# A change to a kernel

A Trainium2 kernel in raw Bass. Each change is traced through the code before it is run; then its result is given, and at the end why.

## The inputs

From the reference program:

~~~python
D_MODEL = 1024
BATCH = 1
SEQ = 512
DEPTH = 2
DEC_BATCH = 8
DEC_SEQ = 1
PAST_LEN = 4096
PAGE_SIZE = 128
N_EVEN = (DEPTH + 1) // 2
N_ODD = DEPTH // 2
POOL_WINDOWS = (2, 4, 8, 16)
POOL_GROUPS = len(POOL_WINDOWS)
POOL_WIDTH = D_MODEL // 2
POOL_GW = POOL_WIDTH // POOL_GROUPS
POOL_BUF = max(POOL_WINDOWS) - 1
MLSTM_HEADS = 4
MLSTM_WIDTH = D_MODEL // 2
MLSTM_HEAD_DIM = MLSTM_WIDTH // MLSTM_HEADS
MLSTM_CHUNK = 128
MIX_WIDTH = POOL_WIDTH + MLSTM_WIDTH
IN_AB = POOL_WIDTH + 4 * MLSTM_WIDTH + 2 * MLSTM_HEADS
S5_GROUP_WIDTH = 16
S5_GROUPS = D_MODEL // S5_GROUP_WIDTH
S5_STATE = 64
S5_CHUNK = 128
S5_DT_MIN = 1e-3
S5_DT_MAX = 1e-1
MOE_GROUPS = 4
MOE_EXPERTS_PER_GROUP = 8
MOE_EXPERTS = MOE_GROUPS * MOE_EXPERTS_PER_GROUP
MOE_TOP_K = 2
MOE_HIDDEN = 256
RMS_EPS = 1e-6
kernel_name = 'hybrid_pool_mlstm_s5_hmoe_step'
~~~

The reference program's inputs, by name, type and shape:

~~~text
x_prompt: float32 [1, 512, 1024]
x_sample: float32 [8, 1, 1024]
state_pool: float32 [1, 8, 15, 512]
state_mlstm_c: float32 [1, 8, 4, 128, 128]
state_mlstm_n: float32 [1, 8, 4, 128]
state_mlstm_m: float32 [1, 8, 4]
state_s5_re: float32 [1, 8, 64, 64]
state_s5_im: float32 [1, 8, 64, 64]
norm_mix: float32 [2, 1024]
norm_ffn: float32 [2, 1024]
norm_final: float32 [1024]
w_in_ab: float32 [1, 1024, 2568]
b_gates: float32 [1, 8]
pool_w: float32 [1, 4, 128, 128]
pool_scale: float32 [1, 512]
w_out_ab: float32 [1, 1024, 1024]
s5_lam_re: float32 [1, 64, 64]
s5_lam_im: float32 [1, 64, 64]
s5_log_step: float32 [1, 64]
s5_b_re: float32 [1, 64, 64, 16]
s5_b_im: float32 [1, 64, 64, 16]
s5_c_re: float32 [1, 64, 16, 64]
s5_c_im: float32 [1, 64, 16, 64]
s5_d: float32 [1, 1024]
w_glu: float32 [1, 1024, 2048]
moe_w_group: float32 [2, 1024, 4]
moe_b_group: float32 [2, 4]
moe_w_expert: float32 [2, 1024, 32]
moe_b_expert: float32 [2, 32]
moe_w_gate: float32 [2, 32, 1024, 256]
moe_w_up: float32 [2, 32, 1024, 256]
moe_w_down: float32 [2, 32, 256, 1024]
~~~

## The kernel

This version passes the check below. Parts that the changes do not touch are left out, as marked.

~~~python
from contextlib import ExitStack
from math import pi
import numpy as np
import concourse.bass as bass
from concourse import mybir
F32 = mybir.dt.float32
I32 = mybir.dt.int32
ALU = mybir.AluOpType
ACT = mybir.ActivationFunctionType
AX = mybir.AxisListType.X
P = 128
D = 1024
KC = D // P
# ... lines 14 to 21 left out
PAIRS = GU // 2
# ... lines 23 to 27 left out
E = 32
CAP = 64
ROUNDS = -(-NT // CAP)
# ... lines 31 to 37 left out
for _name, _n in [("ident", P), ("before", P), ("ones", P), ("causal", P), ("window", 4 * NS),
                  ("iota", P), ("eio", E), ("reve", E), ("revg", 4), ("tokid", 5), ("valid", 5),
                  ("half", 1), ("ramp", 4 * CW), ("head", 4 * P), ("last", P), ("diag", CW)]:
# ... lines 41 to 43 left out
def constants():
# ... lines 45 to 58 left out
    put("iota", np.tile(np.arange(CAP, dtype=np.float32), (P, 2)))
# ... lines 60 to 66 left out
    put("half", (p[:, None] >= CAP).astype(np.float32) - 2.0)
# ... lines 68 to 74 left out
    put("last", np.tile((E - 2) * CAP + np.arange(P, dtype=np.float32), (P, 1)))
    put("diag", (p[:, None] % CW == t[None, :]).astype(np.float32))
    return c
X_AT = 0
CONST_AT = X_AT + 5 * D
GB_AT = CONST_AT + CONSTS + CONSTS % 2
# ... lines 81 to 146 left out
def bass_hybrid_step(nc, T):
    ctx = ExitStack()
    with ctx:
        sems = {}
        def sem(name):
            if name not in sems:
                sems[name] = ctx.enter_context(nc.semaphore(name))
            return sems[name]
# ... lines 155 to 159 left out
        ps = ctx.enter_context(nc.psum_tensor("ps", [P, 8, 512], F32))
# ... lines 161 to 174 left out
        def spread(a, n):
            a = a.unsqueeze(len(a.shape))
            return a.broadcast_to(tuple(a.shape[:-1]) + (n,))
        def spread_mid(a, n):
            a = a.unsqueeze(1)
            return a.broadcast_to((a.shape[0], n) + tuple(a.shape[2:]))
        ident, before, ones, causal = const("ident"), const("before"), const("ones"), const("causal")
        X = place(X_AT, 5, D)
        GB = place(GB_AT, D)
# ... lines 184 to 191 left out
        ss, var, root, rstd = small(5), small(5), small(5), small(5)
# ... lines 193 to 200 left out
        both = small(E)
# ... lines 202 to 213 left out
        GK = small(2, KC)
# ... lines 215 to 218 left out
        def slot(*name):
            s = ring.slot(*name)
            return ps[:, 2 * s:2 * s + 2, :]
# ... lines 222 to 262 left out
        XT = [place(A + 14336 + 512 * b, 4, P) for b in range(2)]
# ... lines 264 to 270 left out
        HB = place(A + 27872, 5, D)
# ... lines 272 to 295 left out
        TMQ = place(A + 13824, 4, NCH)
# ... lines 297 to 330 left out
        def pick_slot(t):
            b, at = ((2, 256), (2, 384), (3, 256), (3, 384), (4, 384))[t]
            return ps[:, b, at:at + P]
        def last_slot(t):
            b = (0, 2, 6, 4, 0)[t]
            return ps[:, b:b + 2, :]
        @block.sync
        def _(sp):
            def load(dst, src, name):
                sp.dma_start(dst, src).then_inc(sem(name), 16)
            load(place(CONST_AT, CONSTS), T["const"], "consts")
            for i in range(TILES):
                load(X[:, i, :], T["x_prompt"][i * P:(i + 1) * P, :], f"x_in_{i}")
            sp.wait_ge(sem("cleared"), 1)
            load(X[0:NS, TILES, :], T["x_sample"], f"x_in_{TILES}")
            load(GB, T["norms"][0], "norm_in")
            load(WG8, T["w_gate8"], "w_gates_in")
            load(bg, T["b_gates"], "small_in")
            load(m0s, T["m0"], "small_in")
            load(pscale, T["pool_scale"], "small_in")
            load(GK, T["norm_ffn"], "small_in")
            for l in range(2):
                load(WR[l], T["w_router"][l], "small_in")
                load(BR[l], T["b_router"][l], "small_in")
            load(PW, T["pool_w"], "pool_in")
            load(PB, T["pool_rows"], "pool_in")
            load(n0s, T["n0"], "n0_in")
            kv = kp.rearrange("(b p) n -> p b n", p=P)
            sp.wait_ge(sem("kz_cleared"), 1)
            sp.dma_start(kv[:, :, 0:KZERO], KZ).then_inc(sem("kz_out"), 16)
            sp.dma_start(zr.rearrange("n (a b) -> (n a) b", a=P // (2 * NS)), KZ.rearrange("p k n -> p (k n)")
                         ).then_inc(sem("kz_out"), 16)
            for n in range(10):
                if n >= 2:
# ... lines 365 to 371 stand in the diff
            ring.wait_emptied(sp, "z", 3)
            sp.dma_start(T["pool_p"], UE[:, :, 528 - 15:528]).then_inc(sem("stored"), 16)
            sp.dma_start(T["pool_us"], us).then_inc(sem("stored"), 16)
            sp.wait_ge(sem("mlstm_parts"), 2)
            sp.dma_start(sdk, ks.rearrange("p h k -> p (h k)")).then_inc(sem("sd_out"), 16)
            sp.dma_start(sdd, SM[:, 0:H]).then_inc(sem("sd_out"), 16)
            sp.dma_start(sdq, qs.rearrange("p h k -> p (h k)")).then_inc(sem("sd_out"), 16)
            sp.dma_start(T["n_s"], n0s.rearrange("p h k -> p (h k)")).then_inc(sem("stored"), 16)
            sp.dma_start(T["m_s"], sden[:, 0:H]).then_inc(sem("stored"), 16)
            ring.wait_full(sp, "z", 19)
            load(WOUT, T["w_out"], "w_out_in")
            sp.wait_ge(sem("sd_out"), 48)
            ring.wait_full(sp, "pw", 3)
            load(KB, sdk.rearrange("n (h k) -> (n h) k", h=H).partition_broadcast(P), "kb_in")
            load(DB, sdd.rearrange("n h -> (n h)").partition_broadcast(P), "kb_in")
            ring.wait_full(sp, "num", TILES - 1)
            for n in range(2):
                load(BIN[n], T["s5_cb"][2 + n], "s5_in")
            load(sp_[0], T["s5_ls"], "s5_in")
            load(sp_[1], T["s5_lr"], "s5_in")
            load(sp_[2], T["s5_li"], "s5_in")
            load(DSK, T["s5_d"], "s5_in")
            sp.wait_ge(sem("mlstm_parts"), 3)
            load(KB, sdq.rearrange("n (h k) -> (n h) k", h=H).partition_broadcast(P), "kb_in")
# ... lines 396 to 400 left out
            def experts(l):
# ... lines 402 to 407 left out
                def turns(r):
                    def pair(p, half, follows):
                        n = 2 * p + E * r
                        if follows:
                            for s in range(2):
                                sp.wait_ge(sem(f"gu_done_{l}"), n + s + 1)
                                load_gate_up(2 * p + 2 + s, s)
                        for s in range(2):
                            if follows:
                                sp.wait_ge(sem(f"down_done_{l}"), n + s + 1)
                                load_down(2 * p + 2 + s, s)
                    if not isinstance(r, int):
                        sp.wait_ge(sem(f"combined_{l}"), r + 4)
                        sp.wait_ge(sem("squares"), 5 * (2 * l + 2) + 5)
                    for s in range(2):
                        load_gate_up(s, s)
                    for s in range(2):
                        load_down(s, s)
                    with sp.Fori(0, E // 4 - 1) as k:
                        pair(2 * k, 0, True)
                        pair(2 * k + 1, 1, True)
                    pair(E // 2 - 2, 0, True)
                    pair(E // 2 - 1, 1, False)
# ... lines 431 to 438 stand in the diff
                            turns(r)
                    sp.wait_ge(sem(f"rounds_done_{l}"), 1)
            sp.wait_ge(sem("x_mixed"), 1)
            for n in range(2):
                load(CIN[n], T["s5_cb"][n], "s5_in")
            experts(0)
            sp.wait_ge(sem("kz_out"), 32)
            sp.wait_ge(sem("down_done_0"), E)
            load(XK[0:NS, 0:L - 1].rearrange("p l d -> p (l d)"), zr[0:NS], "xk_in")
            load(XK[NS + NCH:UC, 1:L].rearrange("p l d -> p (l d)"), zr[NS:2 * NS], "xk_in")
            sp.wait_ge(sem("x_moe"), 1)
            load(H0R, T["s5_h0r"], "s5_in")
            load(H0I, T["s5_h0i"], "s5_in")
            for i in range(0, TILES, 2):
                sp.wait_ge(sem("h_2"), i + 1)
                regroup(sp, i)
# ... lines 455 to 461 stand in the diff
            ring.wait_full(sp, "zs", 7)
            for s in range(L // 2):
                taps(sp, s)
            sp.wait_ge(sem("states_in"), 3)
            sp.dma_start(T["s5_p"], HEND).then_inc(sem("stored"), 16)
            sp.dma_start(T["s5_sr"], SHR).then_inc(sem("stored"), 16)
            sp.dma_start(T["s5_si"], SHI).then_inc(sem("stored"), 16)
            sp.wait_ge(sem("taps_in"), 16 * L)
            ring.wait_full(sp, "y", 3)
            load(WGL[0][:, 0:4], T["w_glu"][0][:, 0:4], "w_glu_in_0")
            ring.wait_full(sp, "y", 7)
            load(WGL[0][:, 4:8], T["w_glu"][0][:, 4:8], "w_glu_in_1")
            load(WGL[1], T["w_glu"][1], "w_glu_in_2")
            sp.wait_ge(sem("x_mixed"), 2)
# ... lines 476 to 481 left out
        def _(pe):
# ... lines 483 to 491 left out
            for l in range(2):
                pe.sem_inc(sem(f"xt_done_{l}"), 4)
# ... lines 494 to 625 left out
            def router(l, main):
                def transpose(i):
# ... lines 628 to 630 left out
                    transposes(("tr", l, i), [(o[:, kc // 4, (kc % 4) * P:(kc % 4) * P + n],
                                               X[0:n, i, kc * P:(kc + 1) * P]) for kc in range(KC)])
# ... lines 633 to 650 left out
            def experts(l):
                def turns(r):
                    pe.wait_ge(sem(f"lists_{l}"), 3 * r + 1)
                    for b, what in enumerate((oh, ohw)):
                        for q in range(10):
                            mm = pe.matmul(ps[:, b, 0:E], OHR[:, q], what[q // 5][:, q % 5], start=q == 0, stop=q == 9)
# ... lines 657 to 659 left out
                    if isinstance(r, int):
                        pe.wait_ge(sem("picks_made"), l + 1)
# ... lines 662 to 664 left out
                    def tokens(p, half, s):
                        g = 2 * half + s
                        pe.wait_ge(sem(f"xg_in_{l}_{g}"), 8 * (p - half) + 128 * r + 16)
                        for b in range(4):
                            mm = pe.transpose(ps[:, s, b * P:(b + 1) * P], XG[g][:, b * P:(b + 1) * P], ident)
                        mm.then_inc(sem(f"xt_done_{l}"), 1)
                    def hidden(p, s):
                        pe.wait_ge(sem(f"act_ready_{l}"), 2 * p + E * r + s + 3)
                        pe.transpose(ps[:, 4 + s, 0:P], ACTB[s], ident).then_inc(sem(f"at_done_{l}"), 1)
                    def down(p, s):
# ... lines 675 to 677 left out
                        for f in range(2):
                            for b in range(2):
                                mm = pe.matmul(ps[CAP * b:CAP * b + CAP, 6 + s, :], AT[s][:, CAP * f:CAP * f + CAP],
                                               WD[s][:, f, 512 * b:512 * b + 512], start=f == 0, stop=f == 1)
                        mm.then_inc(sem(f"down_done_{l}"), 1)
                    def down_last(p, s):
# ... lines 684 to 686 left out
                        for f in range(2):
                            for b in range(2):
                                mm = pe.matmul(ps[CAP * s:CAP * s + CAP, 6 + b, :], AT[s][:, CAP * f:CAP * f + CAP],
                                               WD[s][:, f, 512 * b:512 * b + 512], start=f == 0, stop=f == 1)
                        mm.then_inc(sem(f"down_done_{l}"), 1)
                    def pair(p, half, follows, last=False):
                        for s in range(2):
                            pe.wait_ge(sem(f"wgu_in_{l}_{s}"), 16 * p + 256 * r + 16)
                            pe.wait_ge(sem(f"xt_ready_{l}"), 2 * p + E * r + s + 1)
                            for kc in range(KC):
                                for f in range(2):
                                    mm = pe.matmul(ps[CAP * f:CAP * f + CAP, 2 + s, 0:256],
                                                   XT[s][:, kc % 4, CAP * (kc // 4):CAP * (kc // 4) + CAP],
                                                   WGU[s][:, kc, 256 * f:256 * f + 256],
                                                   start=kc == 0, stop=kc == KC - 1)
                            mm.then_inc(sem(f"gu_done_{l}"), 1)
                        for s in range(2):
                            hidden(p, s)
                            if follows:
                                tokens(p + 1, 1 - half, s)
                            if last:
                                down_last(p, s)
                            else:
                                down(p, s)
                        if l == 0:
                            t = p + 16 * r
                            pe.wait_ge(sem("v_ready"), t + 1)
                            pe.wait_ge(sem("m_copied"), t + 1)
                            for j in range(2):
                                for ri in range(2):
                                    mm = pe.transpose(ps[:, 4 + j, P * (1 + ri):P * (2 + ri)],
                                                      (VR, VI)[ri][half][:, j].rearrange("p l c -> p (l c)"),
                                                      ident)
                            mm.then_inc(sem("m_turned"), 1)
                    for s in range(2):
                        tokens(0, 0, s)
                    with pe.Fori(0, E // 4 - 1) as k:
                        pair(2 * k, 0, True)
                        pair(2 * k + 1, 1, True)
                    pair(E // 2 - 2, 0, True)
                    pair(E // 2 - 1, 1, False, isinstance(r, int))
                    if isinstance(r, int):
                        pe.wait_ge(sem(f"y_ready_{l}"), E + 2)
                        pe.wait_ge(sem("picks_by_act"), 2 * l + 2)
                        for t in range(5):
                            if t == 3 and l == 0:
                                pe.wait_ge(sem("m_copied"), 17)
                            if t == 4:
                                pe.wait_ge(sem(f"combined_{l}"), 1)
                            m = ROWS[t]
# ... lines 737 to 746 left out
                with pe.If(n > CAP):
                    with pe.Fori(1, ROUNDS) as r:
                        with pe.If(n > r * CAP):
# ... lines 750 to 781 left out
            for q in range(8):
# ... lines 783 to 786 left out
                for j in range(4):
# ... lines 788 to 791 left out
                    for h_, g_ in ((HR, GR), (HI, GI)):
                        for b in range(2):
                            half = slice(64 * b, 64 * b + 64)
                            mm = pe.matmul(outs[b], h_[half, pr], g_[half, pr, 1:L + 1], start=False, stop=h_ is HI)
# ... lines 796 to 826 left out
        def tile_squares(act, n, i, junk):
            nc.scalar.activation(junk, X[:, i, :], ACT.Square, accum_out=ss[:, i:i + 1]).then_inc(sem("squares"), 1)
            act.wait_ge(sem("squares"), 5 * n + i + 1)
        def norm_root(act, n):
            act.wait_ge(sem("var_ready"), n + 1)
            nc.scalar.activation(root, var, ACT.Sqrt).then_inc(sem("root_ready"), 1)
        def norm_recip(dve, step, n):
            v = nc.vector
            dve.wait_ge(sem("squares"), 5 * n + 5)
            v.tensor_scalar(var, ss, 1.0 / D, EPS, ALU.mult, ALU.add).then_inc(sem("var_ready"), 1)
            dve.wait_ge(sem("root_ready"), n + 1)
            step(v.reciprocal(rstd, root))
# ... lines 839 to 845 stand in the diff
                dve.wait_ge(sem(f"h_{n}"), i + 1)
        def recut(eng, step, copy, odd):
            def u_out(q):
                take(eng, "u", q)
                give(eng, copy(U[:, 8 * q:8 * q + 8].rearrange("p (b j) n -> p b (j n)", b=2),
                               slot("u", q)[:, :, 0:4 * UC]), "u", q)
            for q in range(odd, 8, 2):
                if q >= 2:
                    ring.wait_full(eng, "u", q - 2)
                copy(XR[odd].rearrange("p (g l c) -> p l g c", g=8, l=L),
                     XK[:, :, q * P:(q + 1) * P].rearrange("p l (g c) -> p l g c", c=CW)
# ... lines 857 to 873 left out
        def store_normed(act, n, src, done):
            for i in range(5):
                act.wait_ge(sem(f"h_{n}"), i + 1)
                act.dma_start(hd[i * P:i * P + ROWS[i], :], tile_rows(src, i)).then_inc(sem(done), 16)
        @block.scalar
        def _(act):
# ... lines 880 to 883 left out
                ins.then_inc(sem("act_steps"), 1)
                act.wait_ge(sem("act_steps"), chain[0])
# ... lines 886 to 893 left out
            for i in (1, 3):
                take(act, "ht", i)
                give(act, a.copy(HT[:, :, i * P:(i + 1) * P], slot("ht", i).rearrange("p b (k n) -> p (b k) n", n=P)),
# ... lines 897 to 899 left out
            step(a.activation(er, er, ACT.Exp, scale=-1.0))
            a.activation(tr_, er, ACT.Ln, bias=1.0).then_inc(sem("gate_exps"), 1)
            def z_out(n, dst, func=ACT.Copy, scale=1.0):
                take(act, "z", n)
                give(act, a.activation(dst.rearrange("p (b n) -> p b n", b=2), slot("z", n)[:, :, 0:HALF], func,
                                       scale=scale), "z", n)
            for n in range(4):
# ... lines 907 to 910 left out
                step(a.copy(UE[:, n, CW:CW + HALF], src[:, 0, 0:HALF]))
                step(a.copy(UE[:, n, CW + HALF:CW + SEQ], src[:, 1, 0:SEQ - HALF]))
                give(act, a.copy(us[:, n], src[:, 1, SEQ - HALF:HALF]), "z", n)
            for n in range(4):
                z_out(4 + n, Zk[:, n], scale=KSCALE)
# ... lines 916 to 932 left out
            for g in range(4):
                take(act, "pw", g)
                give(act, a.activation(MIX[:, g].rearrange("p (b n) -> p b n", b=2), slot("pw", g)[:, :, 0:HALF],
                                       ACT.Copy, scale=pscale[:, g:g + 1]), "pw", g)
# ... lines 937 to 940 left out
            step(a.activation(sp_[5], sp_[3], ACT.Exp, scale=float(L)))
            step(a.activation(sp_[3], sp_[3], ACT.Exp))
            step(a.activation(sp_[6], sp_[4], ACT.Sin, scale=0.5))
            step(a.activation(sp_[4], sp_[4], ACT.Sin))
            act.sem_inc(sem("s5_by_act"), 1)
            def make_bd(q):
                step(a.copy(BD[q], before[:, 0:1].unsqueeze(1).broadcast_to((P, PAIRS, 2 * CW))))
                for g2 in range(2):
                    ins = a.copy(BD[q][64 * g2:64 * g2 + 64, :, CW * g2:CW * g2 + CW],
# ... lines 950 to 953 left out
            def router(l, before):
                n = 2 * l + 1
                for i in range(5):
                    before(i)
                    act.wait_ge(sem("x_tile"), 10 * l + i + 1)
                    tile_squares(act, n, i, place(A + 31040, D))
                    take(act, "tr", l, i)
                    m = ROWS[i]
                    give(act, a.copy(HTB[l][i % 2][:, :, 0:m],
                                     slot("tr", l, i).rearrange("p b (k n) -> p (b k) n", n=P)[:, :, 0:m]),
                         "tr", l, i)
                norm_root(act, n)
# ... lines 966 to 977 stand in the diff
                        step(a.activation(warm, ident[:, 0:1], ACT.Silu))
                        act.wait_ge(sem("picks_by_pe"), 6 * l + 1)
                        act.wait_ge(sem("picks_made"), l + 1)
# ... lines 981 to 991 stand in the diff
                        for h in range(2):
                            act.dma_start(to[:, 512 * h:512 * h + 512], YE[g][CAP * h:CAP * h + CAP]
                                          ).then_inc(sem(f"y_out_{l}_{g}"), 16)
                    def pair(p, half, follows, last=False):
                        n = 2 * p + E * r
                        for s in range(2):
# ... lines 998 to 1005 stand in the diff
                                act.sem_inc(sem(f"y_out_{l}_{2 * half + s}"), 32)
                            act.wait_ge(sem(f"down_done_{l}"), E)
                            a.activation(YL[:, 1], ps[:, 7, :], ACT.Copy, scale=WL[:, E:E + 1]
                                         ).then_inc(sem("picks_by_act"), 1)
# ... lines 1010 to 1016 stand in the diff
                    pair(E // 2 - 2, 0, True)
                    pair(E // 2 - 1, 1, False, isinstance(r, int))
                    act.sem_inc(sem("marks"), 1)
                act.wait_ge(sem("most_ready"), l + 1)
                n = act.value_load(most[0:1, l:l + 1], min_val=0, max_val=NT)
                turns(0)
                step(a.activation(warm, ident[:, 0:1], ACT.Sqrt))
                junk = place(A, D)
                for t in range(5):
                    act.wait_ge(sem(f"combined_{l}"), t + 1)
                    tile_squares(act, 2 * l + 2, t, junk)
                with act.If(n > CAP):
                    with act.Fori(1, ROUNDS) as r:
                        with act.If(n > r * CAP):
                            turns(r)
                    act.wait_ge(sem(f"rounds_done_{l}"), 1)
                    for t in range(5):
                        a.activation(junk, X[:, t, :], ACT.Square, accum_out=ss[:, t:t + 1]
# ... lines 1035 to 1045 left out
            recut(act, step, a.copy, 1)
# ... lines 1047 to 1051 left out
            def y_out(q):
                take(act, "y", q)
                step(a.copy(*y_views(q, 0)))
                give(act, a.copy(*y_views(q, 1)), "y", q)
# ... lines 1056 to 1081 left out
            for i in range(3, 5):
                a.activation(HC[:, i], X[:, i], ACT.Copy, scale=rstd[:, i:i + 1]).then_inc(sem("h_scaled"), 1)
        @block.vector
        def _(dve):
# ... lines 1086 to 1101 left out
            v.memset(X[:, TILES, :], 0.0).then_inc(sem("cleared"), 1)
# ... lines 1103 to 1112 left out
            for l in range(2):
                tt(WR[l], WR[l], spread(GK[:, l], 36), ALU.mult)
# ... lines 1115 to 1137 left out
            for g_ in range(4):
                w = 2.0 ** -(g_ + 1)
                tt(sos[:, g_], slot_flat("ws")[:, g_ * NS:(g_ + 1) * NS], us[:, g_], ALU.add)
                ins = v.scalar_tensor_tensor(DT[:, g_, SEQ:NT], sos[:, g_], w, us[:, g_], ALU.mult, ALU.subtract)
                if g_ < 3:
# ... lines 1143 to 1250 left out
            def mixed(i):
                take(dve, "wo", i)
                n = ROWS[i]
                if i == TILES:
                    sum_parts(X[0:n, i, :].rearrange("p (b n) -> p b n", b=2), False, "wo", i)
                else:
                    give(dve, v.tensor_tensor(X[0:n, i, :], X[0:n, i, :], slot_flat("wo", i)[0:n], ALU.add), "wo", i)
# ... lines 1258 to 1286 left out
            dve.sem_inc(sem("x_mixed"), 1)
            def router(l):
# ... lines 1289 to 1292 left out
                tt(LG, LG, spread(rstd, 36), ALU.mult)
# ... lines 1294 to 1342 left out
                ts(EID, EID, float(CAP), None, ALU.mult)
            def experts(l):
                def turns(r):
# ... lines 1346 to 1355 left out
                    lstep(v.scalar_tensor_tensor(QR, RK, float(CAP), QR, ALU.is_lt, ALU.mult), 12)
# ... lines 1357 to 1359 left out
                    by_pe = (E - 2) * CAP if isinstance(r, int) else E * CAP
# ... lines 1361 to 1363 left out
                    lstep(v.tensor_scalar(RK, RK, -float(CAP), None, ALU.add), 18)
                    dve.wait_ge(sem(f"list_done_{l}"), 2 * r + 1)
                    lstep(v.tensor_scalar(both, ps[:, 0, 0:E], 0.0, 4096.0, ALU.is_equal, ALU.mult), 19)
                    lstep(v.scalar_tensor_tensor(both, ps[:, 0, 0:E], 2.0, both, ALU.mult, ALU.add), 20)
                    lstep(v.tensor_scalar(idx_list[:, :], both, const("half"), None, ALU.add), 21)
                    dve.sem_inc(sem(f"lists_{l}"), 1)
                    dve.wait_ge(sem(f"list_done_{l}"), 2 * r + 2)
                    lstep(v.tensor_copy(WL[:, 0:E], ps[:, 1, 0:E]), 22)
                    dve.sem_inc(sem(f"lists_{l}"), 1)
                    if isinstance(r, int):
                        for t in range(5):
                            step(v.tensor_scalar(OHT[:, t], const("last"), CC[:, 0, t:t + 1], None, ALU.is_equal))
                            stt(OHT[:, t], const("last"), CC[:, 1, t:t + 1], OHT[:, t], ALU.is_equal, ALU.add)
                        for s in range(2):
# ... lines 1378 to 1384 stand in the diff
                            v.tensor_tensor(ACTB[s], SIL[s], ps[:, 2 + s, P:2 * P], ALU.mult
                                            ).then_inc(sem(f"act_ready_{l}"), 1)
# ... lines 1387 to 1392 stand in the diff
                            dve.wait_ge(sem(f"down_done_{l}"), E)
                            v.tensor_scalar(YL[:, 0], ps[:, 6, :], WL[:, E:E + 1], None, ALU.mult
                                            ).then_inc(sem(f"y_ready_{l}"), 2)
                        else:
                            for s in range(2):
                                dve.wait_ge(sem(f"down_done_{l}"), n + s + 1)
                                dve.wait_ge(sem(f"y_out_{l}_{2 * half + s}"), 32 * k + 256 * r + 32)
                                w = WL[:, bass.ds(2 * p + s, 1)].broadcast_to((P, 512))
                                v.tensor_tensor(YE[2 * half + s], ps[:, 6 + s, :], w, ALU.mult
                                                ).then_inc(sem(f"y_ready_{l}"), 1)
                        if l == 0:
# ... lines 1404 to 1414 stand in the diff
                            dve.wait_ge(sem("picks_by_pe"), 6 * l + t + 2)
                            dve.wait_ge(sem(f"yg_in_{l}_{t}"), 32)
                            v.tensor_tensor(X[0:m, t, :], X[0:m, t, :],
                                            last_slot(t).rearrange("p b n -> p (b n)")[0:m], ALU.add
                                            ).then_inc(sem(f"combined_{l}"), 1)
                        dve.wait_ge(sem(f"combined_{l}"), 5)
                    else:
                        for t in range(5):
                            dve.wait_ge(sem(f"yg_in_{l}_{t}"), 32 * r + 32)
                            dve.sem_inc(sem("marks"), 1)
# ... lines 1425 to 1427 left out
                with dve.If(n > CAP):
                    with dve.Fori(1, ROUNDS) as r:
                        with dve.If(n > r * CAP):
# ... lines 1431 to 1469 left out
            for half in (slice(0, PAIRS // 2), slice(PAIRS // 2, PAIRS)):
                for o, h0, x, y, op in ((HR, H0R, RR, RI, ALU.subtract), (HI, H0I, RI, RR, ALU.add)):
                    o, x, y, tc, ts_, tm = (b[:, half] for b in (o, x, y, TC, TS, TMP))
# ... lines 1473 to 1476 left out
                    step(v.tensor_copy(o[:, :, NCH:SC], h0.rearrange("p (r n) -> p r n", n=NS)[:, half]))
                dve.sem_inc(sem("states_in"), 1)
            for q, (x, y, op) in enumerate(((RR, RI, ALU.subtract), (RI, RR, ALU.add))):
                last = TMQ[:, 0, 0:PAIRS]
                tt(HEND[:, q], x[:, :, n], TC[:, :, n], ALU.mult)
                tt(last, y[:, :, n], TS[:, :, n], ALU.mult)
                tt(HEND[:, q], HEND[:, q], last, op)
# ... lines 1484 to 1489 left out
            for ch in range(2):
                for i in range(5):
# ... lines 1492 to 1505 left out
                    dve.sem_inc(sem("sig_used"), 1)
                    xs = X[0:n, i, 512 * ch:512 * ch + 512]
                    tt(xs, xs, GT[q % 2][0:n], ALU.add)
                    if ch:
                        dve.sem_inc(sem("x_tile"), 1)
                        if i >= 2:
                            logits_out(1, i - 2)
            dve.wait_ge(sem("stored"), 16 * 11)
            dve.sem_inc(sem("x_mixed"), 1)
            router(1)
# ... lines 1516 to 1522 stand in the diff
        @block.gpsimd
        def _(pool):
            g_ = nc.gpsimd
            chain = [0]
            def step(ins):
                chain[0] += 1
                ins.then_inc(sem("pool_steps"), 1)
                pool.wait_ge(sem("pool_steps"), chain[0])
            step(g_.memset(KZ, 0.0))
            step(g_.memset(KEEP, 1.0))
            step(g_.memset(KEEP.rearrange("p (c n) -> p c n", c=TILES)[:, :, 0:1], 0.0))
# ... lines 1534 to 1536 left out
            for g in range(4):
                src = UE[:, g]
                for q in range(g + 1):
                    d = 2 ** q
                    dst = TU[q % 2]
                    step(g_.tensor_tensor(dst[:, 2 * d - 1:528], src[:, 2 * d - 1:528], src[:, d - 1:528 - d], ALU.add))
                    src = dst
                other = TU[(g + 1) % 2]
                step(g_.tensor_scalar(other[:, CW:528], src[:, CW:528], 2.0 ** -(g + 1), None, ALU.mult))
                ramp = const("ramp")[:, CW * g:CW * g + CW]
                step(g_.tensor_tensor(other[:, CW:2 * CW], src[:, CW:2 * CW], ramp, ALU.mult))
                step(g_.tensor_tensor(DT[:, g, 0:SEQ], other[:, CW:528], UE[:, g, CW:528], ALU.subtract))
# ... lines 1549 to 1551 left out
            def tt(out, a, b, op):
                step(g_.tensor_tensor(out, a, b, op))
            def ts(out, a, s1, s2, op0, op1=ALU.bypass):
                step(g_.tensor_scalar(out, a, s1, s2, op0, op1))
# ... lines 1556 to 1579 left out
            step(g_.tensor_copy(ur, cs))
            step(g_.tensor_copy(ui, th))
            for _ in range(3):
                cmul(tt, qr_, qi_, ur, ui, ur, ui, t1, t2)
                step(g_.tensor_copy(ur, qr_))
                step(g_.tensor_copy(ui, qi_))
            tt(t1, ur, ur, ALU.mult)
            tt(t2, ui, ui, ALU.mult)
            tt(t1, t1, t2, ALU.add)
            ts(t1, t1, -0.5, 1.5, ALU.mult, ALU.add)
            tt(cs, ur, t1, ALU.mult)
            tt(th, ui, t1, ALU.mult)
            for k in range(5):
                cmul(tt, *UNIT[k + 1], *UNIT[k], *UNIT[k], t1, t2)
            step(g_.memset(PWR[:, :, 0], 1.0))
            step(g_.memset(PWI[:, :, 0], 0.0))
            for j in range(1, L + 1):
                cmul(tt, PWR[:, :, j], PWI[:, :, j], PWR[:, :, j - 1], PWI[:, :, j - 1], lbr, lbi, t1, t2)
            for j in range(L):
# ... lines 1599 to 1610 stand in the diff
                if l == 0:
                    pool.wait_ge(sem("s5_in"), 128)
                    step(g_.tensor_scalar(CIN[1], CIN[1], -1.0, None, ALU.mult))
                def matrices(p, half, t):
                    done = [0]
                    def mul_add(out, a, b, c, d, op, tmp):
                        for o, x, y, f in ((out, a, b, ALU.mult), (tmp, c, d, ALU.mult), (out, out, tmp, op)):
                            done[0] += 1
                            g_.tensor_tensor(o, x, y, f).then_inc(sem("matrix_steps"), 1)
                            pool.wait_ge(sem("matrix_steps"), 12 * t + done[0])
                            pool.sem_inc(sem("marks"), 1)
                    two = bass.ds(2 * p, 2)
                    def by_step(a, n):
                        return a[:, two].unsqueeze(2).broadcast_to((P, 2, n, CW))
# ... lines 1625 to 1632 left out
                    mul_add(VR[half], pr_, br_, pi_, bi_, ALU.subtract, GTMP[:, :, 0:L])
                    mul_add(VI[half], pr_, bi_, pi_, br_, ALU.add, GTMP[:, :, 0:L])
                    pool.sem_inc(sem("v_ready"), 1)
                def turns(r):
                    pool.wait_ge(sem(f"lists_{l}"), 3 * r + 2)
                    pool.sem_inc(sem("marks"), 1)
                    def gather(p, half):
                        t = p + 16 * r
                        now = idx_now[:, 2 * half:2 * half + 2]
                        pool.wait_ge(sem(f"xt_done_{l}"), 2 * t + 2)
                        pool.sem_inc(sem("marks"), 1)
                        g_.tensor_copy(now, idx_list[:, bass.ds(2 * p, 2)]).then_inc(sem(f"idx_{l}"), 1)
                        pool.wait_ge(sem(f"idx_{l}"), t + 1)
                        pool.sem_inc(sem("marks"), 1)
                        for s in range(2):
                            g_.indirect_dma_start(out=XG[2 * half + s], out_offset=None, in_=hd_halves,
                                                  in_offset=bass.IndirectOffsetOnAxis(
                                                      ap=idx_now[:, 2 * half + s:2 * half + s + 1], axis=0),
                                                  bounds_check=2 * NT - 1, oob_is_err=False
                                                  ).then_inc(sem(f"xg_in_{l}_{2 * half + s}"), 16)
                    def pair(p, half, follows):
                        if follows:
                            gather(p + 1, 1 - half)
                        if l == 0:
                            matrices(p, half, p + 16 * r)
                    gather(0, 0)
                    with pool.Fori(0, E // 4 - 1) as k:
                        pair(2 * k, 0, True)
                        pair(2 * k + 1, 1, True)
                    pair(E // 2 - 2, 0, True)
                    pair(E // 2 - 1, 1, False)
# ... lines 1664 to 1666 left out
                    for s in range(4):
                        pool.wait_ge(sem(f"y_out_{l}_{s}"),
                                     256 * r + 288 if s < 2 or not isinstance(r, int) else 256)
                    pool.sem_inc(sem("marks"), 1)
                    stored = ((E - 2) if isinstance(r, int) else E) * CAP
                    for j in range(2):
                        for t in range(5):
# ... lines 1674 to 1677 left out
                            g_.indirect_dma_start(out=X[0:m, t], out_offset=None,
                                                  in_=yd_rows[0:stored],
                                                  in_offset=bass.IndirectOffsetOnAxis(
                                                      ap=idx_back[0:m, 5 * j + t:5 * j + t + 1], axis=0),
                                                  bounds_check=stored - 1, oob_is_err=False, compute_op=ALU.add
                                                  ).then_inc(sem(f"yg_in_{l}_{t}"), 16)
                pool.wait_ge(sem("most_ready"), l + 1)
                n = pool.value_load(most[0:1, l:l + 1], min_val=0, max_val=NT)
                turns(0)
                with pool.If(n > CAP):
                    with pool.Fori(1, ROUNDS) as r:
# ... lines 1689 to 1695 stand in the diff
            step(g_.memset(TS[:, :, 0:1], 0.0))
            for k in range(6):
                phases(tt, 2 ** k)
            pool.sem_inc(sem("phases_ready"), 1)
            pool.wait_ge(sem("s5_in"), 160)
            for o, x, y, op in ((SHR, H0R, H0I, ALU.subtract), (SHI, H0I, H0R, ALU.add)):
                x, y = (z.rearrange("p (r n) -> p r n", n=NS) for z in (x, y))
                tt(o, x, spread(lbr, NS), ALU.mult)
# ... lines 1704 to 1714 stand in the diff
            c_s=(P, NS * H, P), cn_p=(P, H, 129), m_p=(H, 1), s5_p=(P, 2, PAIRS), s5_sr=(P, PAIRS, NS),
            s5_si=(P, PAIRS, NS))
def kernel(**inputs):
    import concourse.bacc as bacc
    from concourse.bass_utils import run_bass_kernel_spmd
    n = {k: np.asarray(a) for k, a in inputs.items()}
    def kmajor(w):
        return w.reshape(KC, P, -1).transpose(1, 0, 2)
    def rep(a):
        return np.broadcast_to(a, (P,) + a.shape)
# ... lines 1725 to 1735 left out
    arrays = dict(
        const=constants(), x_prompt=n["x_prompt"][0], x_sample=n["x_sample"][:, 0],
        norms=np.stack([rep(a) for a in (n["norm_mix"][0], n["norm_ffn"][0], n["norm_mix"][1], n["norm_ffn"][1],
# ... lines 1739 to 1750 left out
        s5_ls=groups(np.broadcast_to(n["s5_log_step"][0][:, None], (GU, 64))),
# ... lines 1752 to 1758 left out
    T, feed = {}, {}
    for k, a in arrays.items():
        feed[f"in_{k}"] = a = np.ascontiguousarray(a)
        T[k] = nc.dram_tensor(f"in_{k}", a.shape, mybir.dt.from_np(a.dtype), kind="ExternalInput").ap()
    for k, s in _OUT.items():
        T[k] = nc.dram_tensor(f"out_{k}", s, F32, kind="ExternalOutput").ap()
    for k, s in _SHAPES.items():
        T[k] = nc.dram_tensor(f"scratch_{k}", s, F32, kind="Internal").ap()
# ... lines 1767 to 1780 left out
~~~

## The check

Each version is built for the chip and then run in the instruction-level simulator with its race detector on. The run must end, and the outputs must be finite and agree with the reference within bounds. A version can fail by a data race, a semaphore race, a deadlock, NaN or inf, wrong values, a read of memory that it has not written, or a refusal by the build. The simulator fills memory that was never written with NaN and refuses most reads of bytes that still belong to an earlier tile. The race detector takes semaphore waits and drains, with what follows from them, as order. Queue order serves between TensorE's matmuls and transposes, except in the row-tile case below; on another engine it does not order a compute instruction's write after an earlier compute instruction's read, whatever the distance. It also counts as data races, when nothing orders them, two engines on one PSUM bank and 32-partition quadrant, reads included; two matmuls from different row tiles of one tiling mode into one bank and quadrant; and two Pool instructions in which different Q7 cores both read or both write the same 16 partitions, the cores being counted from each operand's start partition. A wait on an engine's compute instruction covers its earlier compute instructions. Most reads of SBUF or PSUM bytes last written under another tensor's name are refused, padding included.

## Change 1, to the kernel above

~~~diff
--- before.py
+++ after.py
@@ -365,7 +365,7 @@
                     ring.wait_full(sp, "z", 2 * (n - 2) + 1)
                 load(WIN[n % 2], T["w_in"][n], f"w_in_{n % 2}")
             sp.wait_ge(sem("h_0"), 5)
-            load(GB, T["norms"][1], "norm_in")
+            load(GB, T["norms"][2], "norm_in")
             sp.dma_start(T["pool_s"], T["pool_buf"]).then_inc(sem("stored"), 16)
             sp.wait_ge(sem("w_in_exp"), H + 1)
             load(CS, T["c0"], "c0_in")
@@ -431,8 +431,6 @@
                 sp.wait_ge(sem("most_ready"), l + 1)
                 n = sp.value_load(most[0:1, l:l + 1], min_val=0, max_val=NT)
                 turns(0)
-                sp.wait_ge(sem(f"h_{2 * l + 1}"), 5)
-                load(GB, T["norms"][2 * l + 2], "norm_in")
                 with sp.If(n > CAP):
                     with sp.Fori(1, ROUNDS) as r:
                         with sp.If(n > r * CAP):
@@ -455,7 +453,7 @@
             sp.wait_ge(sem("h_2"), 5)
             load(XK[0:NS, L - 1, :], H2[0:NS, TILES], "xk_in")
             load(XK[NS + NCH:UC, 0, :], H2[0:NS, TILES], "xk_in")
-            load(GB, T["norms"][3], "norm_in")
+            load(GB, T["norms"][4], "norm_in")
             sp.wait_ge(sem("taps_ready"), 1)
             sp.dma_start(kv[:, :, KZERO:KROW], KS).then_inc(sem("taps_out"), 16)
             sp.wait_ge(sem("taps_out"), 16)
@@ -839,7 +837,7 @@
         def norm_scale(dve, step, n, out):
             v = nc.vector
             norm_recip(dve, step, n)
-            dve.wait_ge(sem("norm_in"), 16 * n + 16)
+            dve.wait_ge(sem("norm_in"), 8 * n + 16)
             for i in range(5):
                 v.scalar_tensor_tensor(out[:, i, :], X[:, i, :], rstd[:, i:i + 1], GB, ALU.mult, ALU.mult
                                        ).then_inc(sem(f"h_{n}"), 1)
@@ -966,12 +964,12 @@
                 act.wait_ge(sem("x_mixed"), l + 1)
                 act.wait_ge(sem("rstd_ready"), l + 1)
                 for i in range(5):
-                    a.activation(HB[:, i], X[:, i], ACT.Copy, scale=rstd[:, i:i + 1]).then_inc(sem("h_scaled"), 1)
+                    a.activation(HB[:, i], X[:, i], ACT.Copy, scale=rstd[:, i:i + 1]).then_inc(sem(f"h_{n}"), 1)
+                store_normed(act, n, HB, "h_out")
                 act.wait_ge(sem("softmax_args"), 2 * l + 1)
                 a.activation(gexp, gexp, ACT.Exp).then_inc(sem("softmax_exps"), 1)
                 act.wait_ge(sem("softmax_args"), 2 * l + 2)
                 a.activation(dexp, dexp, ACT.Exp).then_inc(sem("softmax_exps"), 1)
-                store_normed(act, n, HB, "h_out")
             def experts(l):
                 def turns(r):
                     if isinstance(r, int):
@@ -981,11 +979,6 @@
                         step(a.copy(PICK[:, 0:4].rearrange("p (b t) n -> p b (t n)", b=2), ps[:, 2:4, 256:512]))
                         a.copy(PICK[:, 4], pick_slot(4)).then_inc(sem("picks_by_act"), 1)
                     act.sem_inc(sem("marks"), 1)
-                    def tokens(n):
-                        for s in range(2):
-                            act.wait_ge(sem(f"xt_done_{l}"), n + s + 5)
-                            a.copy(XT[s], ps[:, s, :].rearrange("p (b n) -> p b n", b=4)
-                                   ).then_inc(sem(f"xt_ready_{l}"), 1)
                     def store(e, n, g):
                         act.wait_ge(sem(f"y_ready_{l}"), n + 3)
                         to = yd[bass.ds(e, 1)].rearrange("e t c -> (e t) c")
@@ -998,8 +991,6 @@
                             act.wait_ge(sem(f"gu_done_{l}"), n + s + 1)
                             act.wait_ge(sem(f"act_ready_{l}"), n + 2)
                             a.activation(SIL[s], ps[:, 2 + s, 0:P], ACT.Silu).then_inc(sem(f"silu_{l}"), 1)
-                        if follows:
-                            tokens(n + 2)
                         if last:
                             for s in range(2):
                                 act.wait_ge(sem(f"y_out_{l}_{2 * half + s}"), 256)
@@ -1010,7 +1001,6 @@
                             return
                         for s in range(2):
                             store(2 * p + s, n + s, 2 * half + s)
-                    tokens(E * r)
                     with act.Fori(0, E // 4 - 1) as k:
                         pair(2 * k, 0, True)
                         pair(2 * k + 1, 1, True)
@@ -1378,7 +1368,13 @@
                             step(v.tensor_copy(WL[CAP * s:CAP * s + CAP, E:E + 1],
                                                WL[CAP * s:CAP * s + CAP, E - 2 + s:E - 1 + s]))
                         dve.sem_inc(sem("picks_made"), 1)
-                    def pair(p, k, half, last=False):
+                    def tokens(n, s):
+                        dve.wait_ge(sem(f"xt_done_{l}"), n + s + 5)
+                        gain = GK[:, l].rearrange("p (h b) -> p b h", h=2).unsqueeze(3).broadcast_to((P, 4, 2, CAP))
+                        v.tensor_tensor(XT[s].rearrange("p b (h t) -> p b h t", h=2),
+                                        ps[:, s, :].rearrange("p (b h t) -> p b h t", b=4, h=2), gain, ALU.mult
+                                        ).then_inc(sem(f"xt_ready_{l}"), 1)
+                    def pair(p, k, half, follows, last=False):
                         n = 2 * p + E * r
                         for s in range(2):
                             dve.wait_ge(sem(f"silu_{l}"), n + s + 1)
@@ -1387,6 +1383,8 @@
                         for s in range(2):
                             dve.wait_ge(sem(f"at_done_{l}"), n + s + 1)
                             v.tensor_copy(AT[s], ps[:, 4 + s, 0:P]).then_inc(sem(f"at_ready_{l}"), 1)
+                            if follows:
+                                tokens(n + 2, s)
                         if last:
                             for s in range(2):
                                 dve.wait_ge(sem(f"y_out_{l}_{2 * half + s}"), 256)
@@ -1404,11 +1402,13 @@
                             dve.wait_ge(sem("m_turned"), p + 16 * r + 3)
                             v.tensor_copy(M[:, bass.ds(2 * p, 2)].rearrange("p j r n -> p j (r n)"),
                                           ps[:, 4:6, P:3 * P]).then_inc(sem("m_copied"), 1)
+                    for s in range(2):
+                        tokens(E * r, s)
                     with dve.Fori(0, E // 4 - 1) as k:
                         for half in range(2):
-                            pair(2 * k + half, k, half)
-                    pair(E // 2 - 2, E // 4 - 1, 0)
-                    pair(E // 2 - 1, E // 4 - 1, 1, isinstance(r, int))
+                            pair(2 * k + half, k, half, True)
+                    pair(E // 2 - 2, E // 4 - 1, 0, True)
+                    pair(E // 2 - 1, E // 4 - 1, 1, False, isinstance(r, int))
                     if isinstance(r, int):
                         for t in range(5):
                             m = ROWS[t]
@@ -1516,7 +1516,7 @@
             experts(1)
             norm_recip(dve, step, 4)
             dve.sem_inc(sem("rstd_ready"), 1)
-            dve.wait_ge(sem("norm_in"), 80)
+            dve.wait_ge(sem("norm_in"), 48)
             for i in range(3):
                 v.scalar_tensor_tensor(HC[:, i, :], X[:, i, :], rstd[:, i:i + 1], GB, ALU.mult, ALU.mult
                                        ).then_inc(sem("h_4"), 1)
@@ -1599,12 +1599,8 @@
                 step(g_.tensor_copy(BACKR[:, :, j], PWR[:, :, L - 1 - j]))
                 step(g_.tensor_copy(BACKI[:, :, j], PWI[:, :, L - 1 - j]))
             pool.sem_inc(sem("s5_by_pool"), 1)
-            def weigh(l):
-                pool.wait_ge(sem("norm_in"), 16 * (2 * l + 2))
-                for i in range(5):
-                    pool.wait_ge(sem("h_scaled"), 5 * l + i + 1)
-                    g_.tensor_tensor(HB[:, i], HB[:, i], GB, ALU.mult).then_inc(sem(f"h_{2 * l + 1}"), 1)
             def experts(l):
+                pool.wait_ge(sem("x_mixed"), l + 1)
                 for s in range(4):
                     step(g_.memset(XG[s], 0.0))
                 pool.wait_ge(sem("h_out"), 80 * l + 80)
@@ -1689,7 +1685,6 @@
                         with pool.If(n > r * CAP):
                             turns(r)
                     pool.wait_ge(sem(f"rounds_done_{l}"), 1)
-            weigh(0)
             experts(0)
             pool.wait_ge(sem("picks_by_pe"), 6)
             step(g_.memset(TC[:, :, 0:1], 1.0))
@@ -1704,11 +1699,10 @@
                 tt(SHT, y, spread(lbi, NS), ALU.mult)
                 tt(o, o, SHT, op)
             pool.sem_inc(sem("phases_ready"), 1)
-            weigh(1)
             experts(1)
-            pool.wait_ge(sem("norm_in"), 80)
+            pool.wait_ge(sem("norm_in"), 48)
             for i in range(3, 5):
-                pool.wait_ge(sem("h_scaled"), 10 + i - 2)
+                pool.wait_ge(sem("h_scaled"), i - 2)
                 g_.tensor_tensor(HC[:, i], HC[:, i], GB, ALU.mult).then_inc(sem("h_4_pool"), 1)
 _SHAPES = dict(hd=(NT, D), yd=(E, CAP, D), zr=(2 * NS, (L - 1) * D), sdk=(NS, 512), sdq=(NS, 512), sdd=(NS, H), kp=(D, KROW))
 _OUT = dict(y=(NT, D), pool_s=(NS, 14, 512), pool_p=(P, H, 15), pool_us=(P, H, NS), n_s=(NS, 512), m_s=(NS, H),
~~~

### Trace

1. The hunks, in order.
- SP: the second `GB` load takes `norms[2]`; the load inside `experts` and its wait on `h_{2l+1}` go; the load after `h_2` takes `norms[4]`. Semaphore `norm_in`.
- `norm_scale`: waits `norm_in >= 8n+16`.
- ACT `router`: the copies into `HB` increment `h_{n}` in place of `h_scaled`; `store_normed` moves up.
- ACT `tokens` (PSUM banks 0, 1 into `XT[s]`) is removed with its calls.
- DVE `tokens(n, s)` is added: reads `ps[:, s, :]` and `GK[:, l]`, writes `XT[s]`; `xt_done`, `xt_ready`.
- DVE final wait `norm_in >= 48`.
- Pool: `weigh` is removed; `experts` waits on `x_mixed`; final waits `norm_in >= 48`, `h_scaled >= i-2`.

2. `norm_in`. Three printed loads remain: `norms[0]` gives 16, `norms[2]` 32, `norms[4]` 48. `8n+16` is 16 at n=0 and 32 at n=2. Can a later load fill a count early? The second load stands behind `h_0 >= 5` and the third behind `h_2 >= 5`, both raised by `norm_scale` after its own wait. One load is in flight at a time, and each follows the last read of `GB`.

3. `h_scaled`. Only the final `for i in range(3, 5)` on ACT increments it among the printed lines: 1, 2. Pool waits `i - 2` = 1, 2. These match. `h_1` and `h_3` get five increments from ACT, and `store_normed` waits `i + 1` before each DMA of `HB` tile i.

4. The gain. `xt_ready` feeds the matmul with `XT[s][:, kc % 4, CAP*(kc//4):...]`, so block b = kc % 4 and half h = kc // 4, kc = 4h + b. `"p (h b) -> p b h"` with h=2 reads `GK[:, l]` at index 4h + b. The gather agrees: `idx_list = 2*token + half - 2`, partitions from 64 up take the upper 512 features, and the transpose puts them in columns 64 to 127. Shapes: all three operands are (128, 4, 2, 64), three free dims. One tensor input lies in PSUM, the limit for VectorE in the Trainium skill, "PSUM — Partial Sum Buffer"; the other is SBUF from partition 0. The host layout of `norm_ffn` is left out; `tt(WR[l], WR[l], spread(GK[:, l], 36))` uses it as partition by `kc`. `GK` is written by the `small_in` load, and that earlier DVE read precedes `tokens` on the same engine; its wait is left out.

5. `xt_done` and `xt_ready`. PE adds 4 at the start, so transpose group j (from 0) brings `xt_done` to j+5. DVE waits `n+s+5`: 5, 6 for `tokens(0, s)`; 7, 8 in pair 0; 35, 36 in pair 14; none in pair 15. That is 32 increments of `xt_ready` a round, and PE waits `2p + 32r + s + 1`: 1, 2 at p=0, 31, 32 at p=15. The counts hold.

6. Overwrite of bank s. PE `tokens(p+1, s)` writes bank s, which DVE read for pair p. PE waited `xt_ready >= 2p+s+1` before the gate matmuls of pair p, which precede `tokens(p+1)`. Ordered by that wait.

7. Overwrite of `XT[s]`. DVE `tokens(n+2, s)` writes what the matmuls of pair p read. It waits on `xt_done`, raised by a later PE instruction, and a wait covers earlier ones. At the start of a round the same holds for pair 15 of the previous round.

8. Banks 0 and 1 at the start of a round. The list matmuls write them and DVE reads them in `lstep` 19 to 22. PE `tokens(0, 0, s)` waits only `xg_in`, which follows `lists >= 3r+2`, raised after step 21. Bank 1 is read at step 22. The PE lines 657 to 664 between are left out and unchanged; the new DVE read comes after the `xt_done` wait. In the last pair no token read happens, and `last_slot(0)` on banks 0, 1 is written after `y_ready >= E+2`, raised by a later DVE instruction than the last `tokens`. This covers the new reader directly.

9. A cycle? DVE order in pair p: `ACTB` 0, 1; `AT[0]`; tokens 0; `AT[1]`; tokens 1; `YE`. PE order: hidden 0, tokens 0, down 0, hidden 1, tokens 1, down 1. Down 0 needs `AT[0]`, done before DVE blocks on tokens 0, which PE issues before down 0. Likewise for s=1. PE tokens(p+1) needs Pool `gather(p+1)`, which waits `xt_done >= 2t+2` = 2p+4, met already by pair p-1. For l=0 Pool runs `matrices(p-1)` before it; not all of the waits in `matrices` are printed, and PE depended on that gather before the change too, ahead of its own `m_turned(p)`. DVE `m_copied` of pair p-1 precedes pair p. The first `tokens(E*r, s)` comes after `picks_made` and `lists`, which PE and Pool need first. No cycle appears.

10. Waits lost on ACT. The Silu of pair p keeps `gu_done >= n+s+1` and `act_ready >= n+2`, which orders it after the DVE reads of `SIL` and banks 2, 3 in pair p-1. Does PE overwrite bank 2+s in pair p+1 safely? `hidden(p, s)` waited `act_ready >= 2p+s+3`, the DVE read of that bank, itself after `silu`. The `PICK` copy reads banks 2 to 4; the gate matmuls of pair 0 write banks 2, 3 after `xt_ready >= 1`. Before the change that increment came from an ACT instruction later than both copies, so the wait covered them.

11. That chain after the change. ACT runs `step(a.copy(PICK[:, 0:4], ps[:, 2:4, 256:512]))` after `picks_by_pe >= 6l+1` and `picks_made`, then copies `pick_slot(4)` from bank 4 with `picks_by_act`. PE `pair(0)` writes `ps[..., 2+s, 0:256]` after `wgu_in` and `xt_ready >= s+1`. `xt_ready` now comes from DVE `tokens(0, s)`, whose only wait is `xt_done`. The printed PE wait on `picks_by_act >= 2l+2` stands after the last pair. DVE waits on `silu` only after its first `tokens`; Pool `gather` waits on `lists`, `xt_done`, `idx`; SP loads wait on nothing from these copies. So no printed wait puts the ACT read of banks 2, 3 before the PE write. The columns differ (256:512 against 0:256), but the Trainium skill, "PSUM — Partial Sum Buffer", states that different addresses in one bank and quadrant still collide, and the check counts it. Bank 4 is safe: `hidden` follows `act_ready`, `silu`, a later ACT instruction. PE lines 662 to 664 are left out and come before `pair(0)`; they hold the pick producers and are not touched by the change.

12. Pool without `weigh`. The `XG` memsets now follow `x_mixed >= l+1`, a looser order than `h_scaled`, which also followed `rstd_ready`. The placement of `XG` is left out. The `h_out` wait before the gathers stays.

13. Weighing. Counts, gain index and operand rules close. The one order that the removed ACT block carried and nothing printed replaces is step 11: ScalarE reading banks 2 and 3 against TensorE writing them in pair 0 of round 0 in each layer, which every input reaches. The `XG` memsets are a lesser, unprovable risk of the same kind. The forecast is a data race on PSUM banks 2 and 3.

Verdict before the run: it fails with a data race (chance of passing: 12 in 100).

### Result

The version failed with a data race.

~~~text
PsumBankConflict: PSUM bank conflict (core 0): PE WRITE(ps) and the earlier Activation READ(ps) both use PSUM bank 2, partitions 0-31, and nothing orders them: the earlier instruction is Activation instruction #92 and engine PE is only synchronized with Activation instructions through #90.
Prior Instruction I-4170 : ACT TensorCopy wait:S[picks_made]>=1 out=[dt.float32@arena_set+27248:[[52992, 128], [1, 512]]] in=[dt.float32@ps_set+1280:[[4096, 128], [512, 2], [1, 256]]]  update:S[act_steps]++1
Current Instruction I-1561 :  PE Matmult wait:S[xt_ready_0]>=R[PE_tmp_1558] out=[dt.float32@ps_set+1024:[[4096, 64], [1, 256]]] in=[dt.float32@arena_set+10480:[[52992, 128], [1, 256]], dt.float32@arena_set+24816:[[52992, 128], [1, 64]]] start_tensor_calc=True stop_tensor_calc=False tile_size=(128, 64) tile_position=(0, 0) 
~~~

## Trying a fix

Step 11 found this fault. ACT TensorCopy I-4170, at #92, reads banks 2 and 3 into `PICK[:, 0:4]`; PE Matmult I-1561, synchronized with Activation only through #90, writes bank 2 after `xt_ready_0`. PE lacks an early wait on `picks_by_act`.

~~~diff
--- before.py
+++ after.py
@@ -719,4 +719,6 @@
                     for s in range(2):
                         tokens(0, 0, s)
+                    if isinstance(r, int):
+                        pe.wait_ge(sem("picks_by_act"), 2 * l + 1)
                     with pe.Fori(0, E // 4 - 1) as k:
                         pair(2 * k, 0, True)
~~~

Each layer raises `picks_by_act` twice, so `2 * l + 1` is the `PICK[:, 4]` copy, and its wait covers the earlier copy of banks 2 and 3. The `YL` increment needs `down_done`, after the wait. The old `xt_ready` carried the same dependence, so a deadlock is unlikely. What remains is the `XG` memset after `x_mixed`: its placement is left out, and layer 1 has not been reached, so a hidden race there is the main risk. Chance of passing: 77 in 100.

The patched version passed the check.

The pass confirms that the missing order was TensorE's early wait on `picks_by_act`, and that neither a deadlock nor the feared `XG` race shows in the simulator; the patched version was not run on a chip. The patch cures the fault. The gate matmuls of round 0 again wait for the `PICK` copies, as before the change; VectorE keeps `tokens`, and later rounds gain no wait.

## Why change 1 failed

The deciding rule is the check's: two engines on one PSUM bank and quadrant need an order, whatever their columns. Before the change, ScalarE's own `tokens` raised `xt_ready` after the `PICK` copies, so TensorE's wait covered them.

A chip is exposed too (not run): the Trainium skill, "PSUM — Partial Sum Buffer", states that a TensorE write overlapping a ScalarE read there raises `PSUM_COLLISION`, and the reader mostly gets wrong data.

The trace in hindsight. Steps 10 and 11 decided it: they followed the order carried by ScalarE's `xt_ready` increment and found no replacement. Step 8 is false in one point: it calls TensorE lines 657 to 664 left out, but two of them are printed, `if isinstance(r, int):` and `pe.wait_ge(sem("picks_made"), l + 1)`. VectorE raises `picks_made` after `lstep` 22, so in round 0 this wait stands between that read of bank 1 and TensorE's `tokens(0, 0, s)`.

Step 11 guessed that left-out TensorE lines "hold the pick producers"; the message settles only that they give no order past #90. Steps 8 and 10 rested on left-out presets of `y_ready` and `act_ready`, step 4 on the left-out layout of `norm_ffn`, step 9 on left-out waits in `matrices`.

The patched version adds one wait, so it keeps the `XG` memsets doubted in step 12 and the bank 1 access of step 8; the check accepts both, and the gain index, as far as its inputs reach: rounds after the first run only where `n > CAP`. That pass settles nothing about the chip.

To carry over. When a semaphore increment moves from one engine to another, list the earlier instructions of the old engine that a wait on it covered, and check each against what the waiter does next. For PSUM, compare by bank and quadrant, not by column.
